# A change to a kernel

A Trainium2 kernel in raw Bass. Each change is traced through the code before it is run; then its result is given, and at the end why.

## The inputs

From the reference program:

~~~python
D_MODEL = 1024
BATCH = 1
SEQ = 1024
DEPTH = 1
MEM_LEN = 256
HEAD_DIM = 64
D_MIX = D_MODEL
W_CONV = D_MIX // 4
W_RWKV = D_MIX // 4
W_GMLP = D_MIX // 4
W_NSA = D_MIX - W_CONV - W_RWKV - W_GMLP
N_CONV_GROUPS = W_CONV // HEAD_DIM
N_RWKV_HEADS = W_RWKV // HEAD_DIM
N_GMLP_HEADS = W_GMLP // HEAD_DIM
N_NSA_HEADS = W_NSA // HEAD_DIM
CONV_WIDTH = 31
LORA_W = 64
LORA_A = 64
LORA_V = 32
LORA_G = 128
RWKV_COLS = 3 * W_RWKV + LORA_W + LORA_A + LORA_G
RWKV_SIZES = (W_RWKV, W_RWKV, W_RWKV, LORA_W, LORA_A, LORA_G)
GMLP_CHUNK = 128
CMP_LEN = 32
CMP_STRIDE = 16
CMP_HIDDEN = 256
SEL_LEN = 64
SEL_TOPN = 16
WINDOW = 512
Q_BLOCK = 128
ROPE_THETA = 10000.0
N_MEM_HEADS = 4
MEM_HEAD_DIM = D_MODEL // N_MEM_HEADS
N_EXPERTS = 16
N_EXPERT_GROUPS = 4
TOP_K = 2
D_EXPERT = 512
ALPHA = (2 * DEPTH) ** 0.25
BETA = (8 * DEPTH) ** -0.25
LN_EPS = 1e-5
RWKV_GN_EPS = 64e-5
NEG = -1e30
D_IN = sum(IN_SIZES)
kernel_name = 'hybrid_conv_rwkv7_gmlp_nsa_moe_deepnorm'
~~~

The reference program's inputs, by name, type and shape:

~~~text
x: float32 [1, 1024, 1024]
mem: float32 [1, 256, 1024]
ln_in_g: float32 [1024]
ln_in_b: float32 [1024]
w_in: float32 [1, 1024, 2700]
w_out: float32 [1, 1024, 1024]
conv_w: float32 [1, 31, 256]
conv_b: float32 [1, 256]
conv_gn_g: float32 [1, 256]
conv_gn_b: float32 [1, 256]
rwkv_mu: float32 [1, 1024]
rwkv_w0: float32 [1, 256]
rwkv_w_up: float32 [1, 64, 256]
rwkv_a0: float32 [1, 256]
rwkv_a_up: float32 [1, 64, 256]
rwkv_g_up: float32 [1, 128, 256]
rwkv_k_k: float32 [1, 256]
rwkv_k_a: float32 [1, 256]
rwkv_r_k: float32 [1, 256]
rwkv_gn_g: float32 [1, 256]
rwkv_gn_b: float32 [1, 256]
rwkv_v_down: float32 [0, 1024, 32]
rwkv_v_mu: float32 [0, 32]
rwkv_v0: float32 [0, 256]
rwkv_v_up: float32 [0, 32, 256]
gmlp_ln_g: float32 [1, 256]
gmlp_ln_b: float32 [1, 256]
gmlp_w_s: float32 [1, 4, 128, 128]
gmlp_b_s: float32 [1, 4, 128]
nsa_pe_k: float32 [1, 32, 64]
nsa_w1_k: float32 [1, 2048, 256]
nsa_w2_k: float32 [1, 256, 64]
nsa_pe_v: float32 [1, 32, 64]
nsa_w1_v: float32 [1, 2048, 256]
nsa_w2_v: float32 [1, 256, 64]
ln1_g: float32 [1, 1024]
ln1_b: float32 [1, 1024]
xa_wq: float32 [1, 1024, 1024]
xa_wk: float32 [1, 1024, 1024]
xa_wv: float32 [1, 1024, 1024]
xa_wo: float32 [1, 1024, 1024]
ln2_g: float32 [1, 1024]
ln2_b: float32 [1, 1024]
router_w: float32 [1024, 16]
router_bias: float32 [16]
moe_w_gate: float32 [1, 16, 1024, 512]
moe_w_up: float32 [1, 16, 1024, 512]
moe_w_down: float32 [1, 16, 512, 1024]
ln3_g: float32 [1, 1024]
ln3_b: float32 [1, 1024]
~~~

## The kernel

This version passes the check below. Parts that the changes do not touch are left out, as marked.

~~~python
from contextlib import ExitStack
import numpy as np
import concourse.bass as bass
from concourse import mybir
F32 = mybir.dt.float32
I32 = mybir.dt.int32
U32 = mybir.dt.uint32
ALU = mybir.AluOpType
ACT = mybir.ActivationFunctionType
AX = mybir.AxisListType.X
P = 128
D = 1024
T = 1024
# ... lines 14 to 16 left out
TAPS = 31
HD = 64
# ... lines 19 to 25 left out
CONV_V, CONV_G, RW_R, RW_K, RW_V, RW_LORA, RW_GD, GM_U, NS_Q, NS_KVC, NS_KSW = 0, 2, 4, 6, 8, 10, 11, 12, 14, 16, 17
# ... lines 27 to 29 left out
    def __init__(self, eng, sem, start=0):
        self.eng, self.sem, self.start, self.count = eng, sem, start, 0
# ... lines 32 to 47 left out
def stage_input(nc, A, sem, sb, ps, M, actT, proj, nat):
    with ExitStack() as ctx:
# ... lines 50 to 67 left out
        nat_done, nat_kept = sem("nat_done"), sem("nat_kept")
# ... lines 69 to 71 left out
        cw = ctx.enter_context(nc.sbuf_tensor("conv_w", [P, 2, TAPS + 1], F32))
        block = ctx.enter_context(nc.Block())
        @block.gpsimd
        def _(pool):
            nc.gpsimd.memset(zero[:, :], 0.0).then_inc(zeroed, 1)
            pool.wait_ge(zeroed, 1)
            for n in range(NTILE):
                pool.dma_start(A["y_dram"][n], zero[:, :]).then_inc(y_zero, 16)
            pool.wait_ge(y_zero, 16 * NTILE)
# ... lines 81 to 98 left out
        def _(dve):
# ... lines 100 to 114 left out
            for n in range(TAPS):
                for c in range(2):
                    acc = proj[:, CONV_V + c, :]
                    tap = conv_in[:, c, n:n + T]
                    if n == 0:
                        last = nc.vector.tensor_scalar(acc, tap, cw[:, c, 0:1], cw[:, c, TAPS:TAPS + 1], ALU.mult, ALU.add)
                    else:
                        last = nc.vector.scalar_tensor_tensor(out=acc, in0=tap, scalar=cw[:, c, n:n + 1], in1=acc,
# ... lines 123 to 186 left out
def stage_nsa(nc, A, sem, ps, M, actT, proj, nat):
    NC = T // 16 - 1
    SCALE = HD ** -0.5
    SEL, WIN, CMP = range(3)
    units = [(i, kind) for i in range(TT) for kind in (SEL, WIN, CMP)]
    NU = len(units)
    def blocks(u):
# ... lines 194 to 200 left out
    NG = len(groups)
    assert NG % 2 == 0
    bank = {SEL: ps[:, 0:2, :].rearrange("p b n -> p (b n)"), WIN: ps[:, 2:4, :].rearrange("p b n -> p (b n)"), CMP: ps[:, 4, :]}
    with ExitStack() as ctx:
        def sb(name, shape):
            return ctx.enter_context(nc.sbuf_tensor(name, shape, F32))
# ... lines 207 to 211 left out
        kcT, vc = sb("k_cmp_T", [HD, NC]), sb("v_cmp", [NC, HD])
# ... lines 213 to 217 left out
        causal, old = masks[:, 0:P], masks[:, P:2 * P]
# ... lines 219 to 226 left out
        w1_in, cst_in, q_out, q_in = sem("w1_in"), [sem(f"nsa_cst{n}") for n in range(4)], sem("q_out"), sem("q_in")
# ... lines 228 to 232 left out
        scored, maxed, exped, p_turned, pv_done, o_used = (sem(n) for n in "scored maxed exped p_turned pv_done o_used".split())
        kept = [sem("pT_kept_dve"), sem("pT_kept_act")]
        o_turned, o_kept = sem("o_turned"), sem("o_kept")
        rope_tiles = [NS_Q, NS_Q + 1, NS_KSW]
        block = ctx.enter_context(nc.Block())
# ... lines 238 to 285 left out
        def _(dve):
# ... lines 287 to 290 left out
            for half in range(2):
                nc.vector.tensor_tensor(blk[:, 16 * half:16 * half + 16, :], by16[:, :, half:half + NC],
                                        pe_kv[:, 16 * half:16 * half + 16].unsqueeze(2).to_broadcast([P, 16, NC]),
                                        ALU.add).then_inc(blk_ready, 1)
            dve.wait_ge(cst_in[1], 16)
            for n in range(6):
# ... lines 297 to 304 left out
                nc.vector.tensor_tensor(y, rope_tmp[:, 0, :], rope_tmp[:, 1, :], ALU.add).then_inc(rope_done, 1)
# ... lines 306 to 308 left out
            nc.vector.tensor_copy(vc[:, :], ps[0:NC, 5, 0:HD]).then_inc(cmp_ready, 1)
            dve.sem_inc(o_used, 1)
            dve.wait_ge(gates_ready, 1)
            def row_max(u, h):
                i, kind = units[u]
                n = blocks(u)[1] * P if kind != CMP else NC
                dve.wait_ge(scored, h * NU + u + 1)
                nc.vector.tensor_reduce(small[:, 0, u:u + 1], bank[kind][:, 0:n], AX, ALU.max).then_inc(neg_chain, 1)
# ... lines 317 to 319 left out
            def finish(u, h):
# ... lines 321 to 329 left out
                src = ps[:, 7, 0:HD]
# ... lines 331 to 352 left out
            for c in range(2):
                dve.wait_ge(o_turned, c + 1)
                nc.vector.tensor_copy(proj[:, NS_Q + c, :], ps[:, 2 * c:2 * c + 2, :].rearrange("p b n -> p (b n)")).then_inc(o_kept, 1)
        @block.tensor
        def _(pe):
            pe.wait_ge(cst_in[0], 16)
# ... lines 359 to 373 left out
            pe.wait_ge(cst_in[3], 16)
# ... lines 375 to 384 left out
            def scores(u, h):
# ... lines 386 to 389 left out
                at = slice(i * P, i * P + P)
# ... lines 391 to 406 left out
                mm.then_inc(scored, 1)
# ... lines 408 to 452 left out
def stage_gmlp(nc, A, sem, ps, M, actT, proj, nat):
    with ExitStack() as ctx:
        def sb(name, shape):
            return ctx.enter_context(nc.sbuf_tensor(name, shape, F32))
# ... lines 457 to 463 left out
        chain, cst_in = sem("gmlp_dve"), [sem(f"gmlp_cst{n}") for n in range(4)]
# ... lines 465 to 467 left out
        block = ctx.enter_context(nc.Block())
# ... lines 469 to 471 left out
        def _(sp):
            sp.dma_start(gb[:, :, :], A["gmlp_ln"]).then_inc(cst_in[0], 16)
            sp.dma_start(wsT[:, :, :], A["gmlp_wT"]).then_inc(cst_in[1], 16)
            sp.dma_start(bs[:, :, :], A["gmlp_bs"]).then_inc(cst_in[2], 16)
            sp.dma_start(vec[:, :, :], A["conv_gn"]).then_inc(cst_in[3], 16)
        @block.gpsimd
        def _(pool):
            pool.wait_ge(cst_in[1], 16)
            nc.gpsimd.affine_select(out=wsT[:, :, :], in_=wsT[:, :, :], pattern=[[0, NH], [1, P]], compare_op=ALU.is_ge,
                                    fill=0.0, base=0, channel_multiplier=-1).then_inc(w_ready, 1)
        @block.scalar
        def _(act):
# ... lines 484 to 492 left out
            act.wait_ge(cst_in[3], 16)
# ... lines 494 to 498 left out
        def _(dve):
# ... lines 500 to 506 left out
            for t in range(TT):
                last = nc.vector.tensor_scalar(nat[:, t, 0:256], nat[:, t, 0:256], mv[:, t, 0:1], mv[:, t, 3:4],
# ... lines 509 to 511 left out
            dve.wait_ge(cst_in[0], 16)
            v = nat[:, :, 0:256]
            link(nc.vector.tensor_tensor(v, v, gb[:, 0:1, :].to_broadcast([P, TT, 256]), ALU.mult))
            nc.vector.tensor_tensor(v, v, gb[:, 1:2, :].to_broadcast([P, TT, 256]), ALU.add).then_inc(v_ready, 1)
# ... lines 516 to 520 left out
            dve.wait_ge(cst_in[2], 16)
# ... lines 522 to 546 left out
def stage_out(nc, A, sem, ps, M, tag, lhs, w_dram, ln_dram, res_dram, y_dram, actT):
    with ExitStack() as ctx:
        def sb(name, shape):
            return ctx.enter_context(nc.sbuf_tensor(tag + name, shape, F32))
# ... lines 551 to 561 left out
        block = ctx.enter_context(nc.Block())
        @block.sync
        def _(sp):
            for n in range(2):
                sp.dma_start(w[:, :, n * HALF:(n + 1) * HALF], w_dram[:, :, n * HALF:(n + 1) * HALF]).then_inc(w_in[n], 16)
            sp.dma_start(gb[:, :, :], ln_dram).then_inc(gb_in, 16)
            for t in range(TT):
                if t >= 2:
                    sp.wait_ge(summed, t - 1)
                sp.dma_start(res[:, t % 2, :], res_dram[t]).then_inc(res_in[t % 2], 16)
        @block.scalar
        def _(act):
            def keep(t):
                act.wait_ge(turned, t + 1)
                nc.scalar.copy(actT[:, :, t * P:(t + 1) * P],
# ... lines 577 to 588 left out
        def _(dve):
            link = Chain(dve, chain)
            dve.wait_ge(gb_in, 16)
            for t in range(TT):
# ... lines 593 to 595 left out
                nc.vector.scalar_tensor_tensor(out=z[:, j, :], in0=res[:, j, :], scalar=ALPHA,
                                               in1=ps[:, 2 * j:2 * j + 2, :].rearrange("p b n -> p (b n)"),
                                               op0=ALU.mult, op1=ALU.add).then_inc(summed, 1)
# ... lines 599 to 604 left out
        def _(pe):
            def turn(t):
# ... lines 607 to 609 left out
                for k in range(KT):
                    tr = nc.tensor.transpose(ps[:, 4 + 2 * (t % 2) + k // 4, (k % 4) * P:(k % 4 + 1) * P],
                                             yb[:, t % 2, k * P:(k + 1) * P], M.ident)
# ... lines 613 to 626 left out
def stage_rwkv(nc, A, sem, ps, M, actT, proj):
    C = 64
    NCH = T // C
    LEVELS = 6
    DECAY = -float(np.exp(-0.5))
    with ExitStack() as ctx:
        def sb(name, shape):
            return ctx.enter_context(nc.sbuf_tensor("rk_" + name, shape, F32))
# ... lines 635 to 639 left out
        cm = sb("cmask", [P, 5, 2, C])
        i2 = sb("i2", [P, C])
        lw, cum, ag, tmp = sb("lw", [P, 2, T]), sb("cum", [P, 2, T]), sb("a", [P, 2, T]), sb("tmp", [P, 2, T])
        reset = sb("reset", [P, T])
        w_end = sb("w_end", [P, 2, NCH])
        AR = actT[:, 0:4, :].rearrange("p (q x) t -> p q x t", x=2)
        Bt, Kt = actT[:, 4:6, :], actT[:, 6:8, :]
        R, K, V = proj[:, RW_R:RW_R + 2, :], proj[:, RW_K:RW_K + 2, :], proj[:, RW_V:RW_V + 2, :]
        lora, gd = proj[:, RW_LORA, :], proj[:, RW_GD, :]
        gate, bonus = proj[:, CONV_G:CONV_G + 2, :], proj[:, NS_KVC:NS_KVC + 2, :]
        kk = Bt
        i2_in, set_chain, o_kept = s("i2_in"), s("set_chain"), s("o_kept")
        cst_in, chain = [s(f"cst{n}") for n in range(4)], s("dve")
# ... lines 653 to 655 left out
        with nc.Block() as block:
            @block.sync
            def _(sp):
                for n, (dst, name) in enumerate(((vec[:, :, 0:7], "rk_vec"), (mu[:, :], "rk_mu"), (up[:, :, :], "rk_up"),
                                                 (cm[:, :, :, :], "rk_masks"))):
                    sp.dma_start(dst, A[name]).then_inc(cst_in[n], 16)
            @block.scalar
            def _(act):
                act.dma_start(i2[:, :], A["rk_i2"]).then_inc(i2_in, 16)
# ... lines 665 to 667 left out
                act.wait_ge(cst_in[0], 16)
                for n, (dst, col) in enumerate(((lw, 0), (ag, 1))):
                    for c in range(2):
                        act.wait_ge(up_done, 2 * n + c + 1)
                        src = ps[:, 4 * n + 2 * c:4 * n + 2 * c + 2, :].rearrange("p b n -> p (b n)")
                        nc.scalar.activation(dst[:, c, :], src, ACT.Sigmoid, bias=vec[:, c, col:col + 1]).then_inc(up_kept, 1)
                for c in range(2):
                    act.wait_ge(gate_done, c + 1)
                    nc.scalar.copy(gate[:, c, :], ps[:, 2 * c:2 * c + 2, :].rearrange("p b n -> p (b n)")).then_inc(gate_kept, 1)
# ... lines 677 to 680 left out
                nc.scalar.activation(tmp[:, :, :], cum[:, :, :], ACT.Exp).then_inc(exp_ready, 1)
                act.wait_ge(exp_ready, 1)
                nc.scalar.activation(cum[:, :, :], cum[:, :, :], ACT.Exp, scale=-1.0).then_inc(exp_ready, 1)
                nc.scalar.activation(lw[:, :, :], lw[:, :, :], ACT.Exp).then_inc(exp_ready, 1)
            @block.tensor
            def _(pe):
                pe.wait_ge(cst_in[2], 16)
# ... lines 688 to 714 left out
            def _(dve):
                link = Chain(dve, chain)
                tt = nc.vector.tensor_tensor
                dve.wait_ge(cst_in[1], 16)
                for n in (6, 0, 2, 4):
# ... lines 720 to 722 left out
                    for c in range(2):
                        last = nc.vector.scalar_tensor_tensor(out=y[:, c, :], in0=tmp[:, c, :], scalar=mu[:, n + c:n + c + 1],
                                                              in1=y[:, c, :], op0=ALU.mult, op1=ALU.add)
                    link(last)
                    if n == 6:
                        dve.sem_inc(shifted, 1)
                dve.wait_ge(cst_in[0], 16)
                link(nc.vector.tensor_scalar(vec[:, :, 7:8], vec[:, :, 3:4], -1.0, 1.0, ALU.mult, ALU.add))
                for c in range(2):
                    last = nc.vector.tensor_scalar(kk[:, c, :], K[:, c, :], vec[:, c, 2:3], None, ALU.mult)
                link(last)
                tt(tmp[:, :, :], kk, kk, ALU.mult).then_inc(sq_ready, 1)
                dve.wait_ge(norm_ready, 1)
                link(nc.vector.tensor_scalar(tmp[:, :, :], tmp[:, :, :], 1e-12, None, ALU.max))
                link(nc.vector.reciprocal(tmp[:, :, :], tmp[:, :, :]))
                link(tt(kk, kk, tmp[:, :, :], ALU.mult))
                dve.wait_ge(up_kept, 4)
                for c in range(2):
                    last = nc.vector.tensor_scalar(tmp[:, c, :], ag[:, c, :], vec[:, c, 3:4], vec[:, c, 7:8], ALU.mult, ALU.add)
                link(last)
                link(tt(K, K, tmp[:, :, :], ALU.mult))
                for c in range(2):
                    last = nc.vector.scalar_tensor_tensor(out=bonus[:, c, :], in0=R[:, c, :], scalar=vec[:, c, 4:5],
                                                          in1=K[:, c, :], op0=ALU.mult, op1=ALU.mult)
                last.then_inc(bonus_in, 1)
                nc.vector.memset(reset[:, :], 1.0).then_inc(set_chain, 1)
                dve.wait_ge(set_chain, 1)
                link(nc.vector.memset(reset[:, :].rearrange("p (c t) -> p c t", t=C)[:, :, 0:1], 0.0))
                link(nc.vector.tensor_scalar(lw[:, :, :], lw[:, :, :], DECAY, None, ALU.mult))
                for c in range(2):
                    last = nc.vector.tensor_tensor_scan(cum[:, c, :], reset[:, :], lw[:, c, :], 0.0, ALU.mult, ALU.add)
                link(last)
                tt(lw[:, :, :], cum[:, :, :], lw[:, :, :], ALU.subtract).then_inc(cum_ready, 1)
                link(tt(ag[:, :, :], kk, ag[:, :, :], ALU.mult))
                dve.wait_ge(bonus_sum, 1)
                link(nc.vector.scalar_tensor_tensor(out=bonus, in0=ps[:, 0:4, :].rearrange("p (c b) n -> p c (b n)", c=2),
                                                    scalar=float(HD), in1=V, op0=ALU.mult, op1=ALU.mult))
                dve.wait_ge(exp_ready, 3)
                tt(AR[:, :, 1, :], R, tmp[:, :, :], ALU.mult)
                nc.vector.tensor_copy(w_end[:, :, :], tmp[:, :, C - 1:T:C])
                tt(Kt, K, cum[:, :, :], ALU.mult)
# ... lines 764 to 778 stand in the diff
        names = "bd scored masked nat nat_kept ak ak_kept yprod yadd sqd sq_kept sqT_kept g1 g1_turned g1T_kept u u_kept o m s_kept".split()
# ... lines 780 to 908 stand in the diff
            @block.scalar
            def _(act):
                for n in range(4):
                    act.wait_ge(gn[2], n + 1)
                    nc.scalar.activation(tmp[:, n % 2, 0:HALF], ps[:, n % 2, :], ACT.Sqrt, bias=M.gn_eps).then_inc(gn[3], 1)
            @block.tensor
            def _(pe):
                for n in range(4):
                    x = OT[:, n // 2, n % 2 * HALF:n % 2 * HALF + HALF]
                    if n >= 2:
                        pe.wait_ge(gn[3], n - 1)
                    nc.tensor.matmul(ps[:, n % 2, :], M.mean64, x, start=True, stop=True).then_inc(gn[0], 1)
                    pe.wait_ge(gn[1], n + 1)
                    nc.tensor.matmul(ps[:, n % 2, :], M.mean64, tmp[:, n % 2, HALF:T], start=True, stop=True).then_inc(gn[2], 1)
            @block.vector
            def _(dve):
                link = Chain(dve, post)
                for n in range(4):
                    q, cols = n // 2, slice(n % 2 * HALF, n % 2 * HALF + HALF)
                    x = OT[:, q, cols]
                    group_norm(nc, dve, link, x, ps[:, n % 2, :], tmp[:, n % 2, :].rearrange("p (a b) -> p a b", a=2), *gn[:4], n + 1)
                    link(nc.vector.tensor_scalar(x, x, vec[:, q, 5:6], vec[:, q, 6:7], ALU.mult, ALU.add))
                    link(nc.vector.tensor_tensor(x, x, bonus[:, q, cols], ALU.add))
                    link(nc.vector.tensor_tensor(x, x, gate[:, q, cols], ALU.mult))
def stage_memory(nc, A, sem, ps, M, actT, oT):
    ML = 256
    MH = 256
    SCALE = MH ** -0.5
    with ExitStack() as ctx:
        def sb(name, shape):
            return ctx.enter_context(nc.sbuf_tensor("xa_" + name, shape, F32))
        def s(name):
            return sem("xa_" + name)
        memT = sb("memT", [P, KT, ML])
        wq, wk, wv = sb("wq", [P, 2, KT, P]), sb("wk", [P, 2, KT, P]), sb("wv", [P, KT, MH])
# ... lines 944 to 948 left out
        scored, max_chain, maxed, exped, inv_chain, scaled, turned, turned_kept, o_done, o_kept = (
            s(n) for n in "scored max_chain maxed exped inv_chain scaled turned turned_kept o_done o_kept".split())
        block = ctx.enter_context(nc.Block())
        @block.sync
        def _(sp):
            sp.dma_start(memT[:, :, :], A["memT"]).then_inc(mem_in, 16)
            def load(h):
                for dst, name, landed in ((wk, "xa_wk", wk_in), (wq, "xa_wq", wq_in)):
                    sp.dma_start(dst[:, :, :, :].rearrange("p c k n -> p (c k n)"),
                                 A[name][bass.ds(h, 1), :, :].rearrange("o p n -> p (o n)")).then_inc(landed, 16)
                sp.dma_start(wv[:, :, :].rearrange("p k n -> p (k n)"),
                             A["xa_wv"][bass.ds(h, 1), :, :].rearrange("o p n -> p (o n)")).then_inc(wv_in, 16)
            load(0)
            with sp.Fori(1, NH) as h:
                sp.wait_ge(q_done, 2 * h)
                sp.wait_ge(v_done, h)
                load(h)
        @block.scalar
        def _(act):
            with act.Fori(0, NH) as h:
                act.wait_ge(k_done, h + 1)
                nc.scalar.copy(kT[:, :, :].rearrange("p c n -> p (c n)"), ps[:, 6, :]).then_inc(k_kept, 1)
                act.wait_ge(q_done, 2 * h + 1)
                nc.scalar.copy(qT[:, 0, :], ps[:, 0:2, :].rearrange("p b n -> p (b n)")).then_inc(q_kept, 1)
                for t in range(TT):
# ... lines 974 to 978 left out
                    if t:
                        act.wait_ge(o_done, h * TT + t)
                        nc.scalar.copy(oT[:, bass.ds(2 * h, 2), (t - 1) * P:t * P],
                                       ps[:, 4 + (t - 1) % 2, 0:2 * P].rearrange("p (c n) -> p c n", c=2)).then_inc(o_kept, 1)
                act.wait_ge(o_done, (h + 1) * TT)
                nc.scalar.copy(oT[:, bass.ds(2 * h, 2), (TT - 1) * P:T],
                               ps[:, 4 + (TT - 1) % 2, 0:2 * P].rearrange("p (c n) -> p c n", c=2)).then_inc(o_kept, 1)
        @block.vector
        def _(dve):
            def row_max(t, h):
                dve.wait_ge(scored, h * TT + t + 1)
# ... lines 990 to 992 left out
            with dve.Fori(0, NH) as h:
# ... lines 994 to 1008 left out
        def _(pe):
            pe.wait_ge(mem_in, 16)
            def scores(t, h):
# ... lines 1012 to 1015 left out
                mm.then_inc(scored, 1)
            def weigh(t, h):
                pe.wait_ge(scaled, h * TT + t + 1)
                for m in range(2):
                    tr = nc.tensor.transpose(ps[:, 2 + t % 2, m * P:(m + 1) * P], probs[:, t % 2, m * P:(m + 1) * P], M.ident)
                tr.then_inc(turned, 1)
                if t >= 2:
                    pe.wait_ge(o_kept, h * TT + t - 1)
# ... lines 1024 to 1029 left out
            with pe.Fori(0, NH) as h:
# ... lines 1031 to 1056 left out
                pe.wait_ge(o_kept, h * TT + TT)
def stage_route(nc, A, sem, ps, M, actT, slots, gates, bounds):
    NE, NG, EG = 16, 4, 4
    with ExitStack() as ctx:
        def sb(name, shape, dt=F32):
            return ctx.enter_context(nc.sbuf_tensor("rt_" + name, shape, dt))
# ... lines 1063 to 1072 left out
        pair = sb("pair", [P, 6, TT, NG])
# ... lines 1074 to 1079 left out
        w_in, cst_in, tok_in = s("w_in"), s("cst_in"), s("tok_in")
# ... lines 1081 to 1083 left out
        block = ctx.enter_context(nc.Block())
        @block.sync
        def _(sp):
            sp.dma_start(w[:, :, :], A["router_w"]).then_inc(w_in, 16)
            sp.dma_start(cst[:, :], A["route_cst"]).then_inc(cst_in, 16)
            sp.dma_start(tok[:, :], A["token_no"]).then_inc(tok_in, 16)
            sp.wait_ge(zeroed, 1)
            sp.dma_start(A["slot_token"].rearrange("(p n) o -> p (n o)", p=P), zero[:, :]).then_inc(list_zero, 16)
            sp.wait_ge(list_zero, 16)
        @block.gpsimd
        def _(pool):
            nc.gpsimd.memset(zero[:, :], 0).then_inc(zeroed, 1)
            pool.wait_ge(routed, 1)
            pool.wait_ge(list_zero, 16)
            pool.wait_ge(tok_in, 16)
            for n in range(2):
                for t in range(TT):
                    pool.indirect_dma_start(A["slot_token"], bass.IndirectOffsetOnAxis(ap=slots[:, n, t:t + 1], axis=0),
                                            tok[:, t:t + 1], None).then_inc(listed, 16)
            pool.wait_ge(listed, 16 * 2 * TT)
        @block.scalar
        def _(act):
            act.wait_ge(e_in, 1)
            nc.scalar.activation(prob[:, :, :], prob[:, :, :], ACT.Exp).then_inc(expd, 1)
        @block.tensor
        def _(pe):
            pe.wait_ge(w_in, 16)
            for t in range(TT):
                for k in range(KT):
                    mm = nc.tensor.matmul(ps[:, 0, t * NE:(t + 1) * NE], actT[:, k, t * P:(t + 1) * P], w[:, k, :],
                                          start=k == 0, stop=k == KT - 1)
            mm.then_inc(logit, 1)
            pe.wait_ge(mine, 1)
            rhs = tmp[:, :, :].rearrange("p t e -> p (t e)")
            nc.tensor.matmul(ps[:, 1, 0:P], upper, rhs, start=True, stop=True)
            nc.tensor.matmul(ps[:, 2, 0:P], ones, rhs, start=True, stop=True).then_inc(counted, 1)
        @block.vector
        def _(dve):
# ... lines 1122 to 1133 left out
            dve.wait_ge(cst_in, 16)
# ... lines 1135 to 1145 left out
            for n, (a, b) in enumerate(pairs):
                last = tt(pair[:, n], g[:, :, :, a], g[:, :, :, b], ALU.add)
# ... lines 1148 to 1167 left out
            for n in range(2):
                last = tt(gates[:, n, :], r8[:, 2 + n], r8[:, 5], ALU.mult)
            link(last)
            tt(tmp[:, :, :], one1[:, :, :], one2[:, :, :], ALU.add).then_inc(mine, 1)
# ... lines 1172 to 1193 left out
def stage_experts(nc, A, sem, ps, M, bounds):
    FT = 4
    NE = 16
    with ExitStack() as ctx:
        def sb(name, shape, dt=F32):
            return ctx.enter_context(nc.sbuf_tensor("ex_" + name, shape, dt))
# ... lines 1200 to 1212 left out
        block = ctx.enter_context(nc.Block())
# ... lines 1214 to 1216 left out
        def _(sp):
            def load(e, j):
                for dst, name, landed in ((wg, "moe_wg", wg_in), (wu, "moe_wu", wu_in), (wd, "moe_wd", wd_in)):
                    sp.dma_start(dst[:, j, :, :].rearrange("p k n -> p (k n)"),
                                 A[name][bass.ds(e, 1), :, :].rearrange("o p n -> p (o n)")).then_inc(landed[j], 16)
            for j in range(2):
                load(j, j)
            with sp.Fori(1, NE // 2) as i:
                for j in range(2):
                    sp.wait_ge(w_used[j], i)
                    load(2 * i + j, j)
        @block.gpsimd
        def _(pool):
            def gather(n):
                pool.dma_start(idx[:, :], A["slot_token"][bass.ds(n * P, P), :]).then_inc(idx_in, 16)
                pool.wait_ge(idx_in, 16 * n + 16)
                pool.sem_inc(gathering, 1)
                pool.indirect_dma_start(xg[:, :], None, A["x2_dram"].rearrange("t p d -> (t p) d"),
                                        bass.IndirectOffsetOnAxis(ap=idx[:, :], axis=0)).then_inc(x_in, 16)
            gather(0)
            with pool.Fori(1, tiles_of(pool) + 1) as n:
                pool.wait_ge(turned, n)
                gather(n)
                pool.wait_ge(x_in, 16 * n + 16)
        @block.scalar
        def _(act):
            tiles = tiles_of(act)
            act.wait_ge(turned, 1)
            nc.scalar.copy(xT[:, :, :].rearrange("p k n -> p (k n)"), ps[:, 0:2, :].rearrange("p b n -> p (b n)")).then_inc(x_kept, 1)
            with act.Fori(0, tiles) as n:
# ... lines 1247 to 1250 left out
                nc.scalar.copy(xT[:, :, :].rearrange("p k n -> p (k n)"), ps[:, 0:2, :].rearrange("p b n -> p (b n)")).then_inc(x_kept, 1)
                act.wait_ge(y_kept, n + 1)
                act.dma_start(A["y_dram"][bass.ds(n, 1), :, :].rearrange("o p d -> p (o d)"), y[:, :]).then_inc(y_out, 16)
# ... lines 1254 to 1301 left out
def stage_combine(nc, A, sem, ps, M, slots, gates):
    with ExitStack() as ctx:
        def sb(name, shape):
            return ctx.enter_context(nc.sbuf_tensor("cb_" + name, shape, F32))
# ... lines 1306 to 1311 left out
        block = ctx.enter_context(nc.Block())
        @block.sync
        def _(sp):
            sp.dma_start(gb[:, :, :], A["ln3"]).then_inc(gb_in, 16)
            for t in range(TT):
                if t >= 2:
                    sp.wait_ge(ln_done, t - 1)
                sp.dma_start(x2[:, t % 2, :], A["x2_dram"][t]).then_inc(x_in[t % 2], 16)
        @block.gpsimd
        def _(pool):
            rows = A["y_dram"].rearrange("n p d -> (n p) d")
            for t in range(TT):
                if t >= 2:
                    pool.wait_ge(ln_done, t - 1)
                for n, (y, landed) in enumerate(((ya, a_in), (yb, b_in))):
                    pool.indirect_dma_start(y[:, t % 2, :], None, rows,
                                            bass.IndirectOffsetOnAxis(ap=slots[:, n, t:t + 1], axis=0)).then_inc(landed[t % 2], 16)
        @block.scalar
        def _(act):
            for t in range(TT):
                act.wait_ge(var_ready, t + 1)
                nc.scalar.activation(stat[:, t % 2, 14:15], stat[:, t % 2, 13:14], ACT.Sqrt, bias=M.ln_eps).then_inc(std_ready, 1)
                act.wait_ge(ln_done, t + 1)
                act.dma_start(A["out"][t], o[:, t % 2, :]).then_inc(o_out[t % 2], 16)
            for j in range(2):
                act.wait_ge(o_out[j], 16 * (TT // 2))
# ... lines 1338 to 1352 left out
def build(nc, A):
    with ExitStack() as ctx:
        def sb(name, shape, dt=F32):
            return ctx.enter_context(nc.sbuf_tensor(name, shape, dt))
# ... lines 1357 to 1372 left out
        ps = ctx.enter_context(nc.psum_tensor("ps", [P, 8, HALF], F32))
        M.const = sb("consts", [P, CONST_W])
        M.ident = M.const[:, 0:P]
        M.ln_eps = M.const[:, 128:129]
        M.gn_eps = M.const[:, 129:130]
        M.mean64 = M.const[:, 130:130 + P]
        actT = sb("actT", [P, KT, T])
        with ExitStack() as mix:
            proj = mix.enter_context(nc.sbuf_tensor("proj", [P, NPT, T], F32))
            nat = mix.enter_context(nc.sbuf_tensor("nat", [P, TT, NNAT], F32))
# ... lines 1383 to 1436 left out
def kernel(**inputs):
    import concourse.bacc as _bacc
    from concourse.bass_utils import run_bass_kernel_spmd as _run
    I = {k: np.asarray(v) for k, v in inputs.items()}
    sizes = (256, 256, 256, 256, 256, 64, 64, 128, 256, 256, 256, 64, 64, 64, 64, 64, 64, 12)
    names = "val gate r k v wd ad gd u cv q kc vc ks vs kw vw gl".split()
    at = dict(zip(names, np.cumsum((0,) + sizes[:-1])))
# ... lines 1444 to 1499 left out
~~~

## The check

Each version is built for the chip and then run in the instruction-level simulator with its race detector on. The run must end, and the outputs must be finite and agree with the reference within bounds. A version can fail by a data race, a semaphore race, a deadlock, NaN or inf, wrong values, a read of memory that it has not written, or a refusal by the build. The simulator fills memory that was never written with NaN and refuses most reads of bytes that still belong to an earlier tile.

## Change 1, to the kernel above

~~~diff
--- before.py
+++ after.py
@@ -764,15 +764,17 @@
                 link(nc.vector.scalar_tensor_tensor(out=AR[:, :, 0, :], in0=kk, scalar=-1.0, in1=lw[:, :, :],
                                                     op0=ALU.mult, op1=ALU.mult))
                 link(tt(Bt, ag[:, :, :], cum[:, :, :], ALU.mult))
-        bd4 = sb("bd4", [P, 4, 2, P])
-        X, XT = sb("X", [P, 2, P]), sb("XT", [P, 2, P])
-        akT = sb("akT", [P, 2, P])
-        rT = sb("rT", [P, 2, 2, C])
-        bkn = sb("bkn", [P, 2, 2, P])
-        vn = sb("vn", [P, 2, P])
-        vc = sb("vc", [P, 2, C])
-        Y = sb("Y", [P, 2, P])
-        g1, g1T = sb("g1", [P, 2, P]), sb("g1T", [P, 2, P])
+        spare = cum[:, :, :].rearrange("p q t -> p (q t)")
+        bd4 = sb("bd4", [P, 4, 2, 2, P])
+        X, XT = sb("X", [P, 2, 2, P]), sb("XT", [P, 2, 2, P])
+        akT = spare[:, 0:4 * P].rearrange("p (x q c) -> p x q c", x=2, q=2)
+        g1 = spare[:, 4 * P:8 * P].rearrange("p (x q c) -> p x q c", x=2, q=2)
+        g1T = spare[:, 8 * P:12 * P].rearrange("p (x q c) -> p x q c", x=2, q=2)
+        rT = ag[:, :, 0:8 * C].rearrange("p r (n x q c) -> p r n x q c", n=2, x=2, q=2)
+        bkn = sb("bkn", [P, 2, 2, 2, 2, P])
+        vn = lw[:, :, 0:4 * P].rearrange("p r (x q c) -> p r x q c", x=2, q=2)
+        vc = lw[:, :, 4 * P:4 * P + 4 * C].rearrange("p r (x q c) -> p r x q c", x=2, q=2)
+        Y = sb("Y", [P, 2, 2, 2, P])
         U, Ubd = sb("U", [P, 2, C]), sb("Ubd", [P, 2, P])
         S, Sbd = sb("S", [P, 2, C]), sb("Sbd", [P, 2, P])
         low, upp, upi, blocks = cm[:, 0], cm[:, 1], cm[:, 2], cm[:, 3]
@@ -780,129 +782,206 @@
         bd_r, scored, masked, natd, nat_kept, akd, ak_kept, yprod, yadd, sqd, sq_kept, sqT_kept, g1_r, g1_turned, g1T_kept, u_d, u_kept, o_d, m_d, s_kept = (s(n) for n in names)
         loop_chain = s("loop_chain")
         OT = R
+        NPAIR = NCH // 2
+        def steps(eng, pair):
+            pair(0, 0, True, False)
+            with eng.Fori(0, NPAIR // 2 - 1) as i:
+                pair(2 * i + 1, 1, True, True)
+                pair(2 * i + 2, 0, True, True)
+            pair(NPAIR - 1, 1, True, True)
+            pair(NPAIR, 0, False, True)
+        def flat(x):
+            return x.rearrange("p x q c -> p (x q) c")
         def two(x):
-            return x.unsqueeze(2).to_broadcast([P, 2, 2, C])
+            return x.unsqueeze(2).to_broadcast([P, x.shape[1], 2, C])
         def bdv(x):
-            return x.rearrange("p q (b c) -> p q b c", b=2)
-        def msk(m):
-            return m.unsqueeze(1).to_broadcast([P, 2, 2, C])
+            return x.rearrange("p n (b c) -> p n b c", b=2)
+        def msk(m, n=4):
+            return m.unsqueeze(1).to_broadcast([P, n, 2, C])
         def psv(bank, width, at=0):
-            return ps[:, bank, at:at + 2 * width].rearrange("p (q c) -> p q c", q=2)
+            return ps[:, bank, at:at + 4 * width].rearrange("p (n c) -> p n c", n=4)
+        def state_ps(n):
+            return ps[:, 7, n * P:(n + 1) * P].rearrange("p (q c) -> p q c", q=2)
         with nc.Block() as block:
+            @block.gpsimd
+            def _(pool):
+                def spread(n):
+                    for x in range(2):
+                        at = bass.ds((2 * n + x) * C, C)
+                        for m, src in enumerate((AR[:, :, 0, at], Bt[:, :, at], Kt[:, :, at], V[:, :, at])):
+                            nc.gpsimd.tensor_tensor(bdv(bd4[:, m, x]), two(src), msk(blocks, 2), ALU.mult).then_inc(bd_r, 1)
+                pool.wait_ge(cst_in[3], 16)
+                spread(0)
+                with pool.Fori(1, NPAIR) as n:
+                    pool.wait_ge(natd, n)
+                    spread(n)
             @block.vector
             def _(dve):
                 tt = nc.vector.tensor_tensor
+                def answers(n, r, x):
+                    ch = 2 * n + x
+                    dve.wait_ge(u_d, ch + 1)
+                    tt(U[:, :, :], state_ps(0), Y[:, r, x, :, C:P], ALU.add).then_inc(u_kept, 1)
+                    dve.wait_ge(u_kept, 2 * ch + 1)
+                    tt(bdv(Ubd[:, :, :]), two(U[:, :, :]), msk(blocks, 2), ALU.mult).then_inc(u_kept, 1)
+                def advance(n, x):
+                    ch = 2 * n + x
+                    dve.wait_ge(m_d, ch + 1)
+                    tt(S[:, :, :], S[:, :, :], state_ps(2), ALU.add).then_inc(loop_chain, 1)
+                    nc.vector.tensor_copy(OT[:, :, bass.ds(ch * C, C)], state_ps(1)).then_inc(o_kept, 1)
+                    dve.wait_ge(loop_chain, ch + 1)
+                    tt(S[:, :, :], S[:, :, :], w_end[:, :, bass.ds(ch, 1)].to_broadcast([P, 2, C]), ALU.mult).then_inc(s_kept, 1)
+                    dve.wait_ge(s_kept, 2 * ch + 2)
+                    tt(bdv(Sbd[:, :, :]), two(S[:, :, :]), msk(blocks, 2), ALU.mult).then_inc(s_kept, 1)
+                def pair(n, r, fresh, old):
+                    def level(j):
+                        if fresh:
+                            if j < LEVELS - 1:
+                                dve.wait_ge(sqd, n * (LEVELS - 1) + j + 1)
+                                nc.vector.tensor_copy(flat(XT[:, :, :, :]), psv(1, P)).then_inc(sqT_kept, 1)
+                            dve.wait_ge(yprod, n * LEVELS + j + 1)
+                            y = flat(Y[:, r])
+                            tt(y, y, psv(6, P), ALU.add).then_inc(yadd, 1)
+                    if fresh:
+                        dve.wait_ge(scored, n + 1)
+                        tt(bdv(flat(X[:, :, :, :])), two(psv(0, C)), msk(low), ALU.mult)
+                        p1, p2 = (psv(b, P).rearrange("p n (h c) -> p n h c", h=2) for b in (1, 2))
+                        tt(bdv(flat(XT[:, :, :, :])), two(p1[:, :, 0, :]), msk(upp), ALU.mult)
+                        tt(bdv(flat(akT)), two(p2[:, :, 0, :]), msk(upp), ALU.mult).then_inc(masked, 1)
+                        for m, p in enumerate((p1, p2)):
+                            tt(flat(rT[:, r, m]), p[:, :, 1, :], upi[:, 0:1, :].to_broadcast([P, 4, C]), ALU.mult).then_inc(masked, 1)
+                    if old:
+                        answers(n - 1, 1 - r, 0)
+                    if fresh:
+                        dve.wait_ge(akd, n + 1)
+                        nc.vector.tensor_copy(flat(Y[:, r])[:, :, C:P], psv(3, C)).then_inc(ak_kept, 1)
+                    level(0)
+                    level(1)
+                    if old:
+                        advance(n - 1, 0)
+                    level(2)
+                    if old:
+                        answers(n - 1, 1 - r, 1)
+                    level(3)
+                    level(4)
+                    if old:
+                        advance(n - 1, 1)
+                    level(5)
+                    if fresh:
+                        dve.wait_ge(yadd, (n + 1) * LEVELS)
+                        tt(bdv(flat(g1)), two(flat(Y[:, r])[:, :, 0:C]), msk(blocks), ALU.mult).then_inc(g1_r, 1)
                 dve.wait_ge(cst_in[3], 16)
                 nc.vector.memset(S[:, :, :], 0.0)
                 nc.vector.memset(Sbd[:, :, :], 0.0).then_inc(s_kept, 1)
-                with dve.Fori(0, NCH) as c:
-                    at = bass.ds(c * C, C)
-                    for n, src in enumerate((AR[:, :, 0, at], Bt[:, :, at], Kt[:, :, at], V[:, :, at])):
-                        tt(bdv(bd4[:, n]), two(src), msk(blocks), ALU.mult).then_inc(bd_r, 1)
-                    dve.wait_ge(scored, c + 1)
-                    tt(bdv(X[:, :, :]), two(psv(0, C)), msk(low), ALU.mult)
-                    p1, p2 = (psv(b, P).rearrange("p q (x c) -> p q x c", x=2) for b in (1, 2))
-                    tt(bdv(XT[:, :, :]), two(p1[:, :, 0, :]), msk(upp), ALU.mult)
-                    tt(bdv(akT[:, :, :]), two(p2[:, :, 0, :]), msk(upp), ALU.mult).then_inc(masked, 1)
-                    for n, p in enumerate((p1, p2)):
-                        tt(rT[:, n], p[:, :, 1, :], upi[:, 0:1, :].to_broadcast([P, 2, C]), ALU.mult).then_inc(masked, 1)
-                    dve.wait_ge(akd, c + 1)
-                    nc.vector.tensor_copy(Y[:, :, C:P], psv(6, C)).then_inc(ak_kept, 1)
-                    for j in range(LEVELS):
-                        dve.wait_ge(yprod, c * LEVELS + j + 1)
-                        tt(Y[:, :, :], Y[:, :, :], psv(6, P), ALU.add).then_inc(yadd, 1)
-                        if j < LEVELS - 1:
-                            dve.wait_ge(sqd, c * (LEVELS - 1) + j + 1)
-                            nc.vector.tensor_copy(XT[:, :, :], psv(1, P)).then_inc(sqT_kept, 1)
-                    dve.wait_ge(yadd, (c + 1) * LEVELS)
-                    tt(bdv(g1[:, :, :]), two(Y[:, :, 0:C]), msk(blocks), ALU.mult).then_inc(g1_r, 1)
-                    dve.wait_ge(u_d, c + 1)
-                    tt(U[:, :, :], psv(7, C), Y[:, :, C:P], ALU.add).then_inc(u_kept, 1)
-                    dve.wait_ge(u_kept, 2 * c + 1)
-                    tt(bdv(Ubd[:, :, :]), two(U[:, :, :]), msk(blocks), ALU.mult).then_inc(u_kept, 1)
-                    dve.wait_ge(m_d, c + 1)
-                    tt(S[:, :, :], S[:, :, :], psv(5, C), ALU.add).then_inc(loop_chain, 1)
-                    dve.wait_ge(loop_chain, c + 1)
-                    tt(S[:, :, :], S[:, :, :], w_end[:, :, bass.ds(c, 1)].to_broadcast([P, 2, C]), ALU.mult).then_inc(s_kept, 1)
-                    dve.wait_ge(s_kept, 2 * c + 2)
-                    tt(bdv(Sbd[:, :, :]), two(S[:, :, :]), msk(blocks), ALU.mult).then_inc(s_kept, 1)
-                    dve.wait_ge(o_d, c + 1)
-                    nc.vector.tensor_copy(OT[:, :, at], psv(3, C)).then_inc(o_kept, 1)
+                steps(dve, pair)
             @block.scalar
             def _(act):
+                def pair(n, r, fresh, old):
+                    if not fresh:
+                        return
+                    act.wait_ge(natd, n + 1)
+                    nc.scalar.copy(flat(vc[:, r]), psv(3, C))
+                    nc.scalar.copy(flat(Y[:, r])[:, :, 0:C], psv(3, C, 4 * C)).then_inc(nat_kept, 1)
+                    nc.scalar.copy(vn[:, r].rearrange("p x q c -> p (x q c)"), ps[:, 6, :]).then_inc(nat_kept, 1)
+                    for m in range(2):
+                        nc.scalar.copy(bkn[:, r, m].rearrange("p x q c -> p (x q c)"), ps[:, 4 + m, :]).then_inc(nat_kept, 1)
+                    for j in range(LEVELS - 1):
+                        act.wait_ge(sqd, n * (LEVELS - 1) + j + 1)
+                        nc.scalar.copy(X[:, :, :, :].rearrange("p x q c -> p (x q c)"), ps[:, 0, :]).then_inc(sq_kept, 1)
+                    act.wait_ge(g1_turned, n + 1)
+                    nc.scalar.copy(g1T.rearrange("p x q c -> p (x q c)"), ps[:, 2, :]).then_inc(g1T_kept, 1)
                 act.wait_ge(i2_in, 16)
-                with act.Fori(0, NCH) as c:
-                    act.wait_ge(natd, c + 1)
-                    nc.scalar.copy(vc[:, :, :], psv(3, C))
-                    nc.scalar.copy(Y[:, :, 0:C], psv(3, C, 2 * C)).then_inc(nat_kept, 1)
-                    nc.scalar.copy(bkn[:, :, :, :].rearrange("p n q c -> p (n q c)"), ps[:, 4, :]).then_inc(nat_kept, 1)
-                    nc.scalar.copy(vn[:, :, :].rearrange("p q c -> p (q c)"), ps[:, 5, 0:2 * P]).then_inc(nat_kept, 1)
-                    for j in range(LEVELS - 1):
-                        act.wait_ge(sqd, c * (LEVELS - 1) + j + 1)
-                        nc.scalar.copy(X[:, :, :].rearrange("p q c -> p (q c)"), ps[:, 0, 0:2 * P]).then_inc(sq_kept, 1)
-                    act.wait_ge(g1_turned, c + 1)
-                    nc.scalar.copy(g1T[:, :, :].rearrange("p q c -> p (q c)"), ps[:, 2, 0:2 * P]).then_inc(g1T_kept, 1)
+                steps(act, pair)
             @block.tensor
             def _(pe):
                 def mm(out, lhsT, rhs, first=True, last=True):
                     return nc.tensor.matmul(out, lhsT, rhs, start=first, stop=last)
+                both = [(x, q) for x in range(2) for q in range(2)]
+                def state_answers(n, x):
+                    ch = 2 * n + x
+                    if x == 0:
+                        pe.wait_ge(g1T_kept, n + 1)
+                    pe.wait_ge(s_kept, 2 * ch + 1)
+                    pe.wait_ge(o_kept, ch)
+                    for q in range(2):
+                        last = mm(state_ps(0)[:, q], g1T[:, x, q, :], S[:, q, :])
+                    last.then_inc(u_d, 1)
+                def outputs(n, r, x):
+                    ch = 2 * n + x
+                    at = bass.ds(ch * C, C)
+                    pe.wait_ge(nat_kept, 4 * n + 4)
+                    pe.wait_ge(u_kept, 2 * ch + 2)
+                    for q in range(2):
+                        mm(state_ps(2)[:, q], bkn[:, r, 1, x, q, :], vc[:, r, x, q, :], True, False)
+                        last = mm(state_ps(2)[:, q], bkn[:, r, 0, x, q, :], U[:, q, :], False, True)
+                    for q in range(2):
+                        mm(state_ps(1)[:, q], Sbd[:, q, :], AR[:, q, 1, at], True, False)
+                        mm(state_ps(1)[:, q], vn[:, r, x, q, :], rT[:, r, 1, x, q, :], False, False)
+                        last = mm(state_ps(1)[:, q], Ubd[:, q, :], rT[:, r, 0, x, q, :], False, True)
+                    last.then_inc(m_d, 1)
+                def pair(n, r, fresh, old):
+                    def level(j):
+                        if not fresh:
+                            return
+                        if j:
+                            pe.wait_ge(yadd, n * LEVELS + j)
+                            pe.wait_ge(sqT_kept, n * (LEVELS - 1) + j)
+                            pe.wait_ge(sq_kept, n * (LEVELS - 1) + j)
+                        if j < LEVELS - 1:
+                            for x, q in both:
+                                mm(psv(0, P)[:, 2 * x + q], XT[:, x, q, :], X[:, x, q, :])
+                                last = mm(psv(1, P)[:, 2 * x + q], X[:, x, q, :], XT[:, x, q, :])
+                            last.then_inc(sqd, 1)
+                        for x, q in both:
+                            last = mm(psv(6, P)[:, 2 * x + q], XT[:, x, q, :], Y[:, r, x, q, :])
+                        last.then_inc(yprod, 1)
+                    if fresh:
+                        at = [bass.ds((2 * n + x) * C, C) for x in range(2)]
+                        pe.wait_ge(bd_r, 8 * n + 8)
+                        for x, q in both:
+                            mm(psv(0, C)[:, 2 * x + q], bd4[:, 0, x, q, :], Bt[:, q, at[x]])
+                            mm(psv(1, P)[:, 2 * x + q], bd4[:, 1, x, q, :], AR[:, q, :, at[x]])
+                        if old:
+                            pe.wait_ge(g1T_kept, n)
+                        for x, q in both:
+                            last = mm(psv(2, P)[:, 2 * x + q], bd4[:, 2, x, q, :], AR[:, q, :, at[x]])
+                        last.then_inc(scored, 1)
+                        for x, q in both:
+                            mm(psv(3, C)[:, 2 * x + q], bd4[:, 3, x, q, :], i2[:, :])
+                            mm(psv(3, C, 4 * C)[:, 2 * x + q], bd4[:, 0, x, q, :], i2[:, :])
+                            for m, bank in ((1, 4), (2, 5), (3, 6)):
+                                last = nc.tensor.transpose(ps[:, bank, (2 * x + q) * P:(2 * x + q + 1) * P], bd4[:, m, x, q, :], M.ident)
+                        last.then_inc(natd, 1)
+                    if old:
+                        state_answers(n - 1, 0)
+                    if fresh:
+                        pe.wait_ge(masked, 3 * n + 1)
+                        pe.wait_ge(nat_kept, 4 * n + 1)
+                        for x, q in both:
+                            last = mm(psv(3, C)[:, 2 * x + q], akT[:, x, q, :], vc[:, r, x, q, :])
+                        last.then_inc(akd, 1)
+                        pe.wait_ge(nat_kept, 4 * n + 2)
+                        pe.wait_ge(ak_kept, n + 1)
+                        pe.wait_ge(masked, 3 * n + 3)
+                    level(0)
+                    if old:
+                        outputs(n - 1, 1 - r, 0)
+                    level(1)
+                    level(2)
+                    if old:
+                        state_answers(n - 1, 1)
+                    level(3)
+                    if old:
+                        outputs(n - 1, 1 - r, 1)
+                    level(4)
+                    level(5)
+                    if fresh:
+                        pe.wait_ge(g1_r, n + 1)
+                        for x, q in both:
+                            last = nc.tensor.transpose(ps[:, 2, (2 * x + q) * P:(2 * x + q + 1) * P], g1[:, x, q, :], M.ident)
+                        last.then_inc(g1_turned, 1)
                 pe.wait_ge(i2_in, 16)
-                with pe.Fori(0, NCH) as c:
-                    at = bass.ds(c * C, C)
-                    ar = [AR[:, q, :, at] for q in range(2)]
-                    pe.wait_ge(bd_r, 4 * c + 4)
-                    for q in range(2):
-                        mm(psv(0, C)[:, q], bd4[:, 0, q, :], Bt[:, q, at])
-                        mm(psv(1, P)[:, q], bd4[:, 1, q, :], ar[q])
-                        last = mm(psv(2, P)[:, q], bd4[:, 2, q, :], ar[q])
-                    last.then_inc(scored, 1)
-                    for q in range(2):
-                        mm(psv(3, C)[:, q], bd4[:, 3, q, :], i2[:, :])
-                        mm(psv(3, C, 2 * C)[:, q], bd4[:, 0, q, :], i2[:, :])
-                        for n in range(2):
-                            nc.tensor.transpose(ps[:, 4, (2 * n + q) * P:(2 * n + q + 1) * P], bd4[:, 1 + n, q, :], M.ident)
-                        last = nc.tensor.transpose(ps[:, 5, q * P:(q + 1) * P], bd4[:, 3, q, :], M.ident)
-                    last.then_inc(natd, 1)
-                    pe.wait_ge(masked, 3 * c + 1)
-                    pe.wait_ge(nat_kept, 3 * c + 1)
-                    for q in range(2):
-                        last = mm(psv(6, C)[:, q], akT[:, q, :], vc[:, q, :])
-                    last.then_inc(akd, 1)
-                    pe.wait_ge(ak_kept, c + 1)
-                    pe.wait_ge(masked, 3 * c + 3)
-                    for j in range(LEVELS):
-                        if j:
-                            pe.wait_ge(yadd, c * LEVELS + j)
-                            pe.wait_ge(sqT_kept, c * (LEVELS - 1) + j)
-                            pe.wait_ge(sq_kept, c * (LEVELS - 1) + j)
-                        for q in range(2):
-                            last = mm(psv(6, P)[:, q], XT[:, q, :], Y[:, q, :])
-                        last.then_inc(yprod, 1)
-                        if j < LEVELS - 1:
-                            for q in range(2):
-                                mm(psv(0, P)[:, q], XT[:, q, :], X[:, q, :])
-                                last = mm(psv(1, P)[:, q], X[:, q, :], XT[:, q, :])
-                            last.then_inc(sqd, 1)
-                    pe.wait_ge(g1_r, c + 1)
-                    for q in range(2):
-                        last = nc.tensor.transpose(ps[:, 2, q * P:(q + 1) * P], g1[:, q, :], M.ident)
-                    last.then_inc(g1_turned, 1)
-                    pe.wait_ge(g1T_kept, c + 1)
-                    pe.wait_ge(s_kept, 2 * c + 1)
-                    for q in range(2):
-                        last = mm(psv(7, C)[:, q], g1T[:, q, :], S[:, q, :])
-                    last.then_inc(u_d, 1)
-                    pe.wait_ge(nat_kept, 3 * c + 3)
-                    pe.wait_ge(u_kept, 2 * c + 2)
-                    for q in range(2):
-                        mm(psv(3, C)[:, q], Sbd[:, q, :], AR[:, q, 1, at], True, False)
-                        mm(psv(3, C)[:, q], vn[:, q, :], rT[:, 1, q, :], False, False)
-                        last = mm(psv(3, C)[:, q], Ubd[:, q, :], rT[:, 0, q, :], False, True)
-                    last.then_inc(o_d, 1)
-                    for q in range(2):
-                        mm(psv(5, C)[:, q], bkn[:, 1, q, :], vc[:, q, :], True, False)
-                        last = mm(psv(5, C)[:, q], bkn[:, 0, q, :], U[:, q, :], False, True)
-                    last.then_inc(m_d, 1)
+                steps(pe, pair)
         gn = [s(n) for n in "gn_mean gn_sq gn_var gn_std gn_out".split()]
         post = s("gn_post")
         with nc.Block() as block:
~~~

### Trace

1. The hunks, in diff order.
   - Hunk 1 doubles `bd4`, `X` and `XT`, and gives `bkn` and `Y` two copies `r`. It moves `akT`, `g1`, `g1T` into `cum`, `rT` into `ag`, and `vn`, `vc` into `lw`.
   - Hunk 2a adds `steps`, which drives pairs of chunks, `flat`, and wider `psv`. It adds `state_ps`, three column ranges of bank 7.
   - Hunk 2b moves the `bd4` products to gpsimd (`bd_r`, 8 per pair).
   - Hunk 2c rewrites the DVE loop: `answers`, `advance`, `level`.
   - Hunk 2d rewrites the ACT loop: `nat_kept` becomes 4 per pair, with banks 3, 6, 4, 5, then 0, then 2.
   - Hunk 2e rewrites the PE loop over banks 0 to 7. `o_d` is dropped, `m_d` covers both results, and `o_kept` is now waited on.

2. Views. `cum` is [P, 2, 1024], so `spare` has 2048 columns: `akT` 0:512, `g1` 512:1024, `g1T` 1024:1536. `ag[:, :, 0:512]` splits as 2·2·2·64 = 512. `lw` gives `vn` 0:512 and `vc` 512:768 for each `r`. All fit and are disjoint. Are the old contents still needed? `lw`, `ag` and `cum` are last read in the products for `AR`, `Kt` and `Bt`, in the block before; `w_end` is copied from `tmp`. The last of these products goes through `link`. A block's end likely orders the engines.

3. Space: `bd4` 4 to 8 KiB, `X` and `XT` together 2 to 4, `bkn` 2 to 8, `Y` 1 to 4, a growth of 15 KiB. Leaving are `akT` 1, `rT` 1, `vn` 1, `vc` 0.5 and `g1` with `g1T` 2, or 5.5 KiB. The net is 9.5 KiB. Several allocations are left out, so the total cannot be formed.

4. Trips. NCH = 16 and NPAIR = 8. `Fori(0, 3)` gives pairs 1,2 / 3,4 / 5,6, with r = 1, 0. Then come 7 (r = 1) and 8 with `fresh` false. Each pair is fresh once and old once, and `1 - r` names the copy of pair n−1.

5. gpsimd. Its operands are SBUF only: `AR`, `Bt`, `Kt`, `V`, `cm`, `bd4`. Output and inputs have shape [P, 2, 2, 64]. Each Q7 core serves its own partitions, with no chain between these products. May `bd4` be overwritten while PE reads it? `pool.wait_ge(natd, n)` waits on the last reader of pair n−1, and PE waits `bd_r` ≥ 8n+8. Both directions are covered.

6. Banks at the start of pair n.
   - Banks 0 and 1: the last readers are the `X` and `XT` copies of level 4. PE waits for `sq_kept` and `sqT_kept` at 5(n−1)+5 before level 5 of pair n−1.
   - Bank 2: `pe.wait_ge(g1T_kept, n)` precedes its matmuls.
   - Banks 4 and 5: is `nat_kept` = 4n missing here? ACT's `g1T` copy follows the `bkn` copies on a strict FIFO queue, so the same `g1T_kept` wait covers them.
   - Bank 3: `ak_kept` was waited for before level 0.
   - Bank 6: `g1_r` follows DVE's wait for all 6(n) `yadd` increments. Before level 0 of the same pair, `nat_kept` ≥ 4n+2 frees it from the `vn` copy.

7. Bank 7. For chunk 0, `s_kept` is 1 after the memsets, and `u_d` = 1 lets DVE read range 0. `outputs` waits `u_kept` ≥ 2 before writing the bank. DVE reads ranges 2 and 1 after `m_d` = 1. The next `state_answers` (chunk 1) waits `s_kept` ≥ 3 and `o_kept` ≥ 1. For chunk 15 the numbers are 31 and 15. No PE write meets a DVE read here. The accumulating groups run one after another, so a later `start` clears bits only of closed groups. That matches the Trainium skill's PSUM page: `first_mm` clears bits, not data.

8. Could the interleave deadlock? PE order is scores, answers 0, akd, level 0, outputs 0, levels 1 and 2, answers 1, level 3, outputs 1, levels 4 and 5. DVE order is masks, answers 0, akd copy, levels 0 and 1, advance 0, level 2, answers 1, levels 3 and 4, advance 1, level 5. PE's answers 1 needs advance 0, which needs only outputs 0 and level 1. Outputs 1 needs DVE's answers 1, which comes after DVE's level 2 and before its level 3. No cycle closes.

9. The level itself. The removed PE code issued the Y product first, then the squares; DVE waited `yprod` before the `sqd` wait and the `XT` copy. The new PE `level(j)` issues for j < 5:
   - `mm(psv(0, P)[:, 2 * x + q], XT[:, x, q, :], X[:, x, q, :])` and `last = mm(psv(1, P)..., X..., XT...)`, then `last.then_inc(sqd, 1)`;
   - only afterwards `last = mm(psv(6, P)[:, 2 * x + q], XT[:, x, q, :], Y[:, r, x, q, :])` four times, then `yprod`.

   DVE's new `level(j)` does `dve.wait_ge(sqd, n * (LEVELS - 1) + j + 1)`, then `nc.vector.tensor_copy(flat(XT[:, :, :, :]), psv(1, P))`, and only then waits for `yprod`.

10. Does anything hold that copy until the Y matmuls have read `XT`? For pair 0, level 0, `sqd` reaches 1 when the eighth squaring matmul completes. The four Y matmuls still stand behind it in PE's queue and load `XT` as their stationary operand. DVE, past the `ak_kept` copy, needs only `sqd` ≥ 1. `yprod` = 1 comes later, and DVE waits for it after its copy. The Trainium skill's TensorE page has matmuls starting and completing in program order, so `sqd` proves the squares only. An LDWEIGHTS may be pulled ahead, but nothing obliges all four to be done by then. So DVE's write of `XT` and PE's reads of `XT` are unordered.

11. The same happens in a middle pair: n = 3, level 2, `sqd` = 18, while `yprod` = 21 is waited for after the copy. It recurs at levels 0 to 4 of all eight pairs; level 5 has no copy. ACT's `X` copy after `sqd` is harmless, because only the squares read `X`. The PSUM side of the copy is safe, since PE's next write of bank 1 waits for `sqT_kept`.

12. Remaining places. `g1T` is rewritten for pair n+1 only after `g1_turned`, which follows both `state_answers` of pair n on PE. `Y[:, r]`, `vc`, `vn`, `bkn` and `rT` alternate by `r`, so pair n+1 fills the other copy while pair n is finished. `Sbd` and `S` are rewritten after `m_d`, past PE's reads.

13. Weighing. The one fault found is the write-after-read on `XT`, present on every schedule at the first level of pair 0. It needs no special timing to be unordered, and a race detector should report it before any value is compared. Wrong values would be a consequence of the same hazard, met later. The unformed space total is a smaller doubt. The forecast is a data race on `XT` between DVE's copy and PE's Y product.

Verdict before the run: it fails with a data race (chance of passing: 4 in 100).

### Result

The version failed with a data race.

~~~text
RaceCondition: Single-core race (core 0)
WRITE(rk_XT) without proper synchronization with prior op READ(rk_XT) which is PE instruction #1507, but this WRITE is only synchronized with PE instructions through #1506.
Prior Instruction I-3507 :  PE Matmult out=[dt.float32@ps_set+3072:[[4096, 128], [1, 128]]] in=[dt.float32@rk_Y_set:[[1024, 128], [1, 128]], dt.float32@rk_XT_set:[[512, 128], [1, 128]]] start_tensor_calc=True stop_tensor_calc=True tile_size=(128, 128) tile_position=(0, 0) 
Current Instruction I-2980 : DVE TensorCopy wait:S[rk_sqd]>=1 out=[dt.float32@rk_XT_set:[[512, 128], [1, 512]]] in=[dt.float32@ps_set+512:[[4096, 128], [1, 512]]]  update:S[rk_sqT_kept]++1
~~~

## Trying a fix

Step 10 found this. PE instruction #1507 is a Y product whose stationary operand is `rk_XT`; DVE's TensorCopy I-2980 overwrites it after only `rk_sqd` >= 1, which proves #1506. The copy also needs `yprod`; waiting for that first keeps the squares first on PE.

~~~diff
--- before.py
+++ after.py
@@ -837,8 +837,8 @@
                     def level(j):
                         if fresh:
+                            dve.wait_ge(yprod, n * LEVELS + j + 1)
                             if j < LEVELS - 1:
                                 dve.wait_ge(sqd, n * (LEVELS - 1) + j + 1)
                                 nc.vector.tensor_copy(flat(XT[:, :, :, :]), psv(1, P)).then_inc(sqT_kept, 1)
-                            dve.wait_ge(yprod, n * LEVELS + j + 1)
                             y = flat(Y[:, r])
                             tt(y, y, psv(6, P), ALU.add).then_inc(yadd, 1)
~~~

`yprod` is raised by the last of the four Y products, so every PE read of `XT` at that level precedes the copy, at levels 0 to 4 of all pairs. PE issues those products without waiting for the copy, so no deadlock arises. Counts and space are unchanged. The remaining risk is a race or wrong value in later pairs that the early stop hid; the recounted bank 7 and `r` copies look sound. Chance of passing: 91 in 100.

The patched version passed the check.

The pass confirms that the reported race is gone and that it hid no second fault that the check sees; the patched version was not run on a chip. The patch cures the fault: with one `XT`, the copy has to follow the Y products. Issuing the Y products before the squares in PE's `level(j)`, as the removed code did, would be another place to mend.

## Why change 1 failed

The deciding rule is from the Trainium skill's overview: engines run in parallel and synchronize only through semaphores. An increment on a matmul therefore says nothing of the reads by matmuls issued behind it. Before the change, PE issued the Y products ahead of the squares, so `sqd` covered both, and DVE had waited for `yprod` as well. A chip is exposed to overwritten weights too; whether the overwrite ever comes first there was not run.

The trace in hindsight. The forecast was right. Step 10 decided it, and step 9 had set out the reversed order against the removed code. Recounts agree: 18 and 21 at pair 3, level 2; 31 and 15 for chunk 15; a net growth of 9.5 KiB. Step 3 could not form the space total because allocations are left out; the failing version reaching the race report, and the patched version passing with no allocation changed, settle that doubt. Step 2's ordering at a block's end was inferred from the passing kernel. The pass of the patched version also fits the closures on banks, gpsimd and deadlock, for the simulator.

To carry over. When a change reorders matmuls around a semaphore increment, list every later matmul that still reads the buffer which the increment's waiter overwrites. The increment covers the matmuls issued up to it, not those behind it.
